# A change to a kernel

A Trainium2 kernel in raw Bass. Each change is traced through the code before it is run; then its result is given, and at the end why.

## The inputs

From the reference program:

~~~python
D_MODEL = 1024
BATCH = 1
SEQ = 512
DEPTH = 2
N_MIXERS = 2
N_SUBLAYERS = 3
ATTN_HEADS = 8
ATTN_HEAD_DIM = D_MODEL // (2 * ATTN_HEADS)
ATTN_V_DIM = 2 * ATTN_HEAD_DIM
Q_BLOCK = 128
NUM_BUCKETS = 32
MAX_DISTANCE = 128
HGRN_EXPAND = 128
HGRN_HEADS = D_MODEL // HGRN_EXPAND
HGRN_FORGET_DIM = HGRN_HEADS * HGRN_EXPAND
HGRN_HEAD_V = D_MODEL // HGRN_HEADS
HGRN_CHUNK = 64
D_FF = 2816
N_ATTN_LAYERS = (DEPTH + 1) // 2
N_HGRN_LAYERS = DEPTH // 2
EPS = 1e-6
DEPTH_2 = 1
GLA_HEADS = 4
GLA_DK = 48
GLA_DV = 96
GLA_GATE_RANK = 16
GLA_GATE_NORM = 16.0
GLA_CHUNK = 64
DSA_HEADS = 6
DSA_DH = 64
IDX_HEADS = 4
IDX_DIM = 32
TOPK_MAX = 256
QUERY_BLOCK = 128
POOL_GROUPS = 4
POOL_GC = 64
POOL_WINDOWS = (2, 4, 8, 16)
REL_BUCKETS = 32
REL_MAX_DIST = 128
GLA_W = GLA_HEADS * GLA_DV
DSA_W = DSA_HEADS * DSA_DH
POOL_W = POOL_GROUPS * POOL_GC
D_MIX = GLA_W + DSA_W + POOL_W
IN_COLS = sum(IN_SIZES)
_drawn_inputs = setup_inputs
def setup_inputs(seed=0):
    out = dict(first_inputs(seed))
    for name, value in second_inputs(seed + 1).items():
        if name != "x":
            out[name + "_2"] = value
    return out
def setup_inputs(seed=0):
    import zlib
    import numpy as np
    out = dict(_drawn_inputs(seed))
    spreads = {}
    factors = {'norm_g': 4.046,
     'attn_q_gain': 8.0,
     'attn_k_gain': 8.0,
     'attn_subln_gain': 8.0,
     'hgrn_out_gain': 25.08,
     'gla_gate_b_2': 18.137,
     'gla_norm_g_2': 22.685,
     'rel_bias_2': 64.0,
     'pool_scale_2': 18.654,
     'norm_g_2': 3.616,
     'gla_gate_w2_2': 3.954}
    for name, (base, spread) in spreads.items():
        noise = np.random.default_rng([zlib.crc32(name.encode()), seed]).standard_normal(out[name].shape)
        drawn = base * np.exp(spread * noise) if base else spread * noise
        out[name] = jnp.asarray(drawn.astype(out[name].dtype))
    for name, factor in factors.items():
        out[name] = (out[name] * factor).astype(out[name].dtype)
    return out
~~~

## The kernel

This version passes the check below. Parts that the changes do not touch are left out, as marked.

~~~python
from contextlib import ExitStack
import concourse.bass as bass
from concourse import mybir
P = 128
T = 512
D = 1024
KD = D // P
TT = T // P
FF = 2816
KF = FF // P
KH = KF // 2
SLOT = KH * P
EPS = 1e-6
HEADS = 8
# ... lines 15 to 17 left out
DH = 6
# ... lines 19 to 75 left out
class Line:
    def __init__(self, eng, own):
        self.eng, self.own, self.count, self.last, self.i, self.per = eng, own, {}, None, None, {}
    def __call__(self, ins, sem=None):
        sem = sem or self.own
        ins.then_inc(sem, 1)
        self.count[sem.name] = self.count.get(sem.name, 0) + 1
        self.last = sem
        return ins
    def value(self, sem):
        n = self.count.get(sem.name, 0)
        per = self.per.get(sem.name, 0)
        return self.i * per + n if self.i is not None and per else n
    def settle(self):
        if self.last is not None:
            self.eng.wait_ge(self.last, self.value(self.last))
# ... lines 92 to 105 left out
def program(nc, x, c, ada_w, ada_b, norm_g, ffn_w_in, ffn_w_down, attn_w_qkv, attn_w_o, attn_q_gain,
# ... lines 107 to 110 left out
    with ctx:
        def sb(name, shape, dt=F32, where=ctx):
            return where.enter_context(nc.sbuf_tensor(name, shape, dt))
        def sem(name):
            return ctx.enter_context(nc.semaphore(name))
        xT = sb("xT", [P, KD, T])
# ... lines 117 to 121 left out
        ada = sb("ada", [P, 4, D])
        ada_sum = sb("ada_sum", [P, D])
        ident = sb("ident", [P, P])
        ones = sb("ones", [P, P])
# ... lines 126 to 129 left out
        cact = sb("cact", [P, KD])
        scale_col = sb("scale_col", [P, KD])
        gate_col = sb("gate_col", [P, KD])
        small = sb("small", [P, 64])
        sumsq = sb("sumsq", [P, T])
        sq = sb("sq", [P, T])
        rstd = sb("rstd", [P, T])
        lnt = sb("lnt", [P, T])
        tmp = sb("tmp", [P, 4, T])
        eight = sb("eight", [P, 3, 8])
        gend = sb("gend", [P, 2, 8])
        ph = ExitStack()
        g_hi = sb("g_hi", [P, KF, T], F32R, ph)
        g_lo = sb("g_lo", [P, KF, T], F32R, ph)
        ph.close()
        ph = ExitStack()
# ... lines 146 to 152 stand in the diff
        ph.close()
        ph = ExitStack()
        aq = sb("aq", [P, 2, T], F32, ph)
# ... lines 156 to 167 left out
        ph = ExitStack()
# ... lines 169 to 179 left out
        on = sb("on", [P, HEADS, T], F32, ph)
# ... lines 181 to 184 left out
        ph = ExitStack()
# ... lines 186 to 199 left out
        spare = ada[:, :, :].rearrange("p a (b n) -> p (a b) n", n=T)
# ... lines 201 to 203 left out
        poolw = sb("poolw", [P, 2, P], F32, ph)
        poolc = sb("poolc", [P, 2, 16], F32, ph)
        w2 = sb("w2", [P, 2, P], F32, ph)
# ... lines 207 to 215 stand in the diff
        hi_ready = sem("hi_ready")
        lo_ready = sem("lo_ready")
        used = sem("used")
# ... lines 219 to 224 left out
        setup2 = sem("setup2")
        const_ready = sem("const_ready")
        ident_ready = sem("ident_ready")
        tables_in = sem("tables_in")
        setup_sw = sem("setup_sw")
# ... lines 230 to 236 stand in the diff
        x_ready = sem("x_ready")
        sq_ready = sem("sq_ready")
        sum_ready = sem("sum_ready")
        rms_ps = sem("rms_ps")
# ... lines 241 to 250 left out
        dve_own = sem("dve_own")
        pool_own = sem("pool_own")
        bias_ps = sem("bias_ps")
        bias_sb = sem("bias_sb")
        bias_out = sem("bias_out")
# ... lines 256 to 330 left out
        eps_c, one_c, nlam_c = small[:, 0:1], small[:, 1:2], small[:, 2:3]
        lb_c, lb1_c = small[:, 8:16], small[:, 16:24]
        subg_c = small[:, 3:4]
        qg_c = small[:, 4:5]
        bank_of = [0, 0]
        ada_v = ada_w.rearrange("l (k p) n -> l k p n", p=P)
# ... lines 337 to 344 left out
        def plus(i, per, base):
            return base if i is None else i * per + base
# ... lines 347 to 349 left out
        def landings(n):
            total = 0
            for m in range(n % 4, n + 1, 4):
                if m >= FIRST["OUT"]:
                    total += 2
                elif m >= FIRST["P2"]:
# ... lines 356 to 360 left out
        def token_rstd(t):
            return small[:, 60 + t:61 + t]
        def final_gain_dve(dve, line, j):
# ... lines 364 to 366 left out
            line(nc.vector.tensor_scalar(tmp[:, j % 2, :], xT[:, j, :], cols[:, 0, 56 + j:57 + j], None, ALU.mult), fin_t)
        def final_turn(pe, j):
# ... lines 369 to 371 left out
            for t in range(TT):
                s = slice(t * P, (t + 1) * P)
                bank = B[4] if j == KD - 1 and t % 2 else B[2 + j % 2]
                last = nc.tensor.transpose(bank[:, s], tmp[:, j % 2, s], ident[:, :])
            last.then_inc(fin_ps, 1)
        def final_copy_act(act, line, j):
            act.wait_ge(fin_ps, j + 1)
            line(nc.scalar.activation(x_rows[:, :, j * P:(j + 1) * P],
# ... lines 380 to 386 stand in the diff
            last.then_inc(rms_ps, 1)
            pe.wait_ge(sq_ready, KD * 8)
            for t in range(TT):
                last = nc.tensor.matmul(B[6][:, t:t + 1], sq[:, t * P:(t + 1) * P], ones[:, 0:1],
                                        start=True, stop=True)
            last.then_inc(rms_ps, 1)
            final_turn(pe, KD - 1)
        def final_source(t, a, b):
            if b == KD:
                return B[3 + t % 2][:, t * P:(t + 1) * P]
            return x_rows[:, t, a * P:b * P]
        def final_act(act, line):
            act.wait_ge(fin_sum, 1)
            line(nc.scalar.activation(small[:, 60:64], small[:, 60:64], ACT.Ln, bias=eps_c, scale=1.0 / D))
            line.settle()
            line(nc.scalar.activation(small[:, 60:64], small[:, 60:64], ACT.Exp, scale=-0.5), rstd_ready)
            line.settle()
            act.wait_ge(fin_ps, KD)
            for t in (0, 2):
                for a, b in FIN:
                    line(nc.scalar.activation(x_rows[:, t, a * P:b * P], final_source(t, a, b), ACT.Copy,
                                              scale=token_rstd(t)), fin_even)
        def final_dve(dve, line):
            dve.wait_ge(rms_ps, 8)
            line(nc.vector.tensor_copy(small[:, 60:64], B[5][:, 0:TT]))
            dve.wait_ge(rms_ps, 9)
            line.settle()
            line(nc.vector.tensor_tensor(small[:, 60:64], small[:, 60:64], B[6][:, 0:TT], ALU.add), fin_sum)
# ... lines 415 to 417 left out
            for t in (1, 3):
                for a, b in FIN:
                    line(nc.vector.tensor_scalar(x_rows[:, t, a * P:b * P], final_source(t, a, b), token_rstd(t), None,
                                                 ALU.mult), fin_odd)
        def first_tile(q, kk):
            return ada_first[:, 8 * q + kk, :]
        def load_ada(pool, q, kk, l, col, i=None):
            pool.wait_ge(ada_used, plus(i, 8, 8 * (q - 1) + kk - 3 if 8 * (q - 2) + kk >= 4 else 8))
            pool.dma_start(ada[:, kk % 4, :], ada_v[l, kk, :, col]).then_inc(ada_landed[kk % 4], 16)
        def ada_loads(pool, q0, parts):
            with pool.Fori(0, parts) as i:
                for kk in range(8):
                    load_ada(pool, q0, kk, q0 // 9, bass.ds(plus(i, D, (q0 % 9) * D), D), i)
# ... lines 431 to 442 left out
        def sibling(h, v, side):
            nb = T >> (v + 1)
            half = totals(h, v).rearrange("p (b two) -> p b two", two=2)[:, :, side:side + 1]
            return half.broadcast_to((P, nb, 1 << v))
# ... lines 447 to 463 left out
        def bias_tiles(act, dst, m, heads):
            src = bass.AP(tensor=bias_dram, offset=m * 8 * P * 640 + P - 1, ap=[[639, P], [P * 640, heads], [1, T]])
# ... lines 466 to 469 left out
        def first_half_hi(act, line, m):
# ... lines 471 to 473 left out
            line(nc.scalar.activation(w_hi[:, n % 2, 0:HALF], raw[:, n % 4, 0:HALF], ACT.Copy), half_hi)
# ... lines 475 to 479 left out
        def weights_pe(pe, n, k, i=None):
            if n in HALVED and i is None:
# ... lines 482 to 487 left out
        def split_hi(act, line, n, i=None):
# ... lines 489 to 504 left out
        def split_lo(dve, line, n, i=None):
# ... lines 506 to 521 left out
        def residual_dve(dve, line, n, j, i=None):
# ... lines 523 to 525 left out
            xj = xT[:, bass.ds(jj, 1), :].rearrange("p a n -> p (a n)") if i is not None else xT[:, j, :]
            gc = gate_col[:, bass.ds(jj, 1)] if i is not None else gate_col[:, j:j + 1]
            line(nc.vector.scalar_tensor_tensor(out=xj, in0=bank[:, :], scalar=gc, in1=xj,
                                                op0=ALU.mult, op1=ALU.add), x_ready)
# ... lines 530 to 535 left out
            dve.wait_ge(sq_ready, line.value(x_ready))
            line(nc.vector.tensor_tensor(sumsq[:, :], sumsq[:, :], sq[:, :], ALU.add), sum_ready)
        def residual_act(act, line, n, count, j, i=None):
            jj = plus(i, 2, j)
            if j == KD - 1:
                nc.scalar.preload_act_table_set("natural_log_exp_and_others")
                split_hi(act, line, n + 2)
            act.wait_ge(x_ready, plus(i, 2, count))
            xj = xT[:, bass.ds(jj, 1), :].rearrange("p a n -> p (a n)") if i is not None else xT[:, j, :]
            line(nc.scalar.activation(sq[:, :], xj, ACT.Square), sq_ready)
# ... lines 546 to 560 left out
        def product_pair(pe, m, banks):
            n = FIRST[NEXT[m]]
            pe.wait_ge(lo_ready, n + 2)
            for k, (xh, xl) in enumerate(H_TILES):
# ... lines 565 to 570 left out
                for b in range(2):
# ... lines 572 to 576 left out
                    elif k == KD // 2 - 1 and b == 0:
# ... lines 578 to 602 left out
                    last = nc.tensor.matmul(o, xh, wl, start=False, stop=(k == KD - 1))
            last.then_inc(used, 1)
        def idle_turns(count):
# ... lines 606 to 626 stand in the diff
                line(nc.scalar.activation(h_hi[:, j, :], tmp[:, j % 4, :], ACT.Identity, bias=shift), hhi_ready)
                if j == 5:
                    first_half_hi(act, line, m)
            if after:
                nc.scalar.preload_act_table(after)
        def norm_dve(dve, line, m):
            if m < 6:
                line(nc.vector.tensor_scalar(scale_col[:, :], mod[:, 24 * m + 8:24 * m + 16], 1.0, None, ALU.add))
# ... lines 635 to 642 left out
            dve.wait_ge(rms_ps, m + 1)
            line(nc.vector.memset(sumsq[:, :], 0.0))
            line.settle()
            dve.wait_ge(rstd_ready, m + 1)
            def lower(j):
                dve.wait_ge(hhi_ready, KD * m + j + 1)
                shift = mod[:, 24 * m + j:24 * m + j + 1] if m < 6 else small[:, 7:8]
                line(nc.vector.scalar_tensor_tensor(out=h_lo[:, j, :], in0=tmp[:, j % 4, :], scalar=shift,
                                                    in1=h_hi[:, j, :].bitcast(F32), op0=ALU.add,
                                                    op1=ALU.subtract), h_ready)
            for j in range(KD):
                if j >= 4:
                    dve.wait_ge(h_ready, KD * m + j - 3)
                line(nc.vector.scalar_tensor_tensor(out=tmp[:, j % 4, :], in0=xT[:, j, :],
# ... lines 657 to 664 left out
        def ffn_pe(pe, name, fidx, q0, parts):
# ... lines 666 to 685 left out
            with pe.Fori(0, KD // 2) as i:
                for s in range(2):
                    pe.wait_ge(x_ready, plus(i, 2, xb + s - 1))
# ... lines 689 to 701 left out
        def ada_pe(pe, q, i=None):
            pe.wait_ge(ada_used, plus(i, 8, 8 * q))
            for j in range(KD):
                col = B[4][:, bass.ds(plus(i, 8, 8 * q + j), 1)] if i is not None else B[4][:, 8 * q + j:8 * q + j + 1]
# ... lines 706 to 736 stand in the diff
                last.then_inc(row_ps, 1)
# ... lines 738 to 744 stand in the diff
                    pe.wait_ge(row_sb, j // 4 + 1)
                row = tmp[0:1, j // 4, (j % 4) * P:(j % 4 + 1) * P]
                last = nc.tensor.matmul(B[4][:, j:j + 1], row, ones[0:1, 0:1], start=True, stop=True)
            last.then_inc(ada_done, 1)
        def ada_dve(dve, line, q, kk, i=None):
            if q == 1:
                dve.wait_ge(first_landed[8 + kk], 16)
                tile = first_tile(1, kk)
            else:
                dve.wait_ge(ada_landed[kk % 4], plus(i, 32, 16 * (2 * (q - 2) + kk // 4 + 1)))
                tile = ada[:, kk % 4, :]
            if kk == 0:
                if q > 1:
                    dve.wait_ge(ada_done, plus(i, 1, q))
                line(nc.vector.tensor_scalar(ada_sum[:, :], tile, cact[:, 0:1], None, ALU.mult), ada_used)
            else:
                dve.wait_ge(ada_used, plus(i, 8, 8 * (q - 1) + kk))
                line(nc.vector.scalar_tensor_tensor(out=ada_sum[:, :], in0=tile, scalar=cact[:, kk:kk + 1],
                                                    in1=ada_sum[:, :], op0=ALU.mult, op1=ALU.add), ada_used)
        def ada_take(dve, line, q0, parts):
# ... lines 765 to 767 left out
            if a < m:
                line(nc.vector.tensor_tensor(mod[:, a:m], B[4][:, a:m], cols[:, 1, a:m], ALU.add))
            if b > P:
                line(nc.vector.tensor_tensor(mod[:, P:b], B[4][:, P:b], cols[:, 0, C_AB:C_AB + b - P], ALU.add))
            line.settle()
        def ffn_act(act, line, name, fidx, parts):
            n0 = FIRST[name]
            def up(n, i, m):
                for s in range(2):
# ... lines 777 to 783 left out
                    line(nc.scalar.activation(sq[:, :], B[2 * s][:, :], ACT.Silu), silu_ready)
                    act.wait_ge(gt_ready, plus(i, 2, f0 + 1))
                    fi = g_hi[:, bass.ds(plus(i, 2, 2 * m + s), 1), :].rearrange("p a n -> p (a n)")
                    line(nc.scalar.activation(fi, tmp[:, s, :], ACT.Copy), ghi_ready)
# ... lines 788 to 797 left out
            line.loop(0, KD // 2 - 1, lambda i: down(n0 + UP, i, 0), ((hi_ready, 4), (sq_ready, 2)))
            down(n0 + UP + 4 * (KD // 2 - 1), None, KD // 2 - 1)
        def ffn_dve(dve, line, name, fidx, q0, parts):
            n0 = FIRST[name]
            def up(n, i, m, with_ada):
                for s in range(2):
                    if m or s:
                        split_lo(dve, line, n + 2 * s + 1, i)
                    if with_ada:
                        for kk in ((0, 1, 2), (5, 6, 7))[s]:
                            ada_dve(dve, line, q0 + m, kk, i)
# ... lines 809 to 812 left out
                    line(nc.vector.tensor_tensor(tmp[:, s, :], sq[:, :], B[2 * s + 1][:, :], ALU.mult), gt_ready)
                    if with_ada:
                        for kk in ((3, 4), ())[s]:
                            ada_dve(dve, line, q0 + m, kk, i)
                    dve.wait_ge(ghi_ready, plus(i, 2, f0 + 1))
                    f = bass.ds(plus(i, 2, 2 * m + s), 1)
# ... lines 819 to 836 left out
            line.loop(0, KD // 2 - 1, lambda i: down(n0 + UP, i, 0), ((lo_ready, 4), (x_ready, 2), (sum_ready, 2)))
            down(n0 + UP + 4 * (KD // 2 - 1), None, KD // 2 - 1)
        def back_pe(pe, name, ybase, tiles, rows_of=None, pair=None, by_tile=False, skip=0):
            xb = KD * RES_OF[name]
            for j in range(skip, KD):
                if j >= 2:
                    pe.wait_ge(x_ready, xb + j - 1)
# ... lines 844 to 914 left out
        def rows_dve(dve, line, base, heads, comps, extra):
            s_t = a_of(comps)
            n = heads * TT
            def maxima(u):
# ... lines 919 to 923 left out
                for cc in range(comps):
                    if comps == 2:
                        bias = toep1[:, h, T - w:T]
                        line(nc.vector.tensor_tensor_reduce(out=s_t[:, u % 3, cc, 0:w],
                                                            in0=score_bank(u, comps, cc)[:, 0:w],
                                                            in1=bias, scale=1.0, scalar=LOW, op0=ALU.add, op1=ALU.max,
                                                            accum_out=m_col(u, cc)))
# ... lines 931 to 1016 left out
        def head_out_dve(dve, line, m, osb, gain, ors, y, gate=None, y1=None):
# ... lines 1018 to 1042 left out
        def attention_pe(pe):
            n0 = FIRST["QKV"]
            def sums(h):
# ... lines 1046 to 1048 left out
                nc.tensor.matmul(B[7][:, :], ones[:, :], osq1[:, :], start=True, stop=True).then_inc(o_ss, 1)
            def aux(b):
# ... lines 1051 to 1053 left out
                if b % 3 < 2:
                    nc.tensor.matmul(B[2][:, :], halves[:, :], sq[:, :], start=True, stop=True).then_inc(headss, 1)
# ... lines 1056 to 1184 left out
        def hgrn_pe(pe):
# ... lines 1186 to 1213 left out
            def sums(h):
# ... lines 1215 to 1217 left out
                nc.tensor.matmul(B[7][:, :], ones[:, :], sq[:, :], start=True, stop=True).then_inc(o_ss, 1)
# ... lines 1219 to 1480 left out
        TURNS = ("wi", ("gv", 0), ("gv", 1), "k0", ("gv", 2), "k1", ("dv", 0), ("dv", 1), ("dv", 2))
# ... lines 1482 to 1488 left out
        END = DSA_AT + 2 * (DH * TT + 3)
# ... lines 1490 to 1514 left out
        def y_act(act, line, m):
# ... lines 1516 to 1519 left out
            line(nc.scalar.activation(y_pair(Y_TILES[m])[0][0:r], y_source(m), ACT.Copy), y_hi)
# ... lines 1521 to 1525 left out
        def out_part(pe, j, ms):
            n = FIRST["OUT"] + j
            if ms[0] == 0:
# ... lines 1529 to 1531 left out
                else:
                    pe.wait_ge(x_ready, KD * RES_OF["OUT"] + j - 1)
# ... lines 1534 to 1546 left out
        def second_pool(pool, line):
# ... lines 1548 to 1567 left out
            for i in range(1, TT):
                pool.wait_ge(ix_a, IH * i)
                line(g.affine_select(out=score_of(i), in_=score_of(i), compare_op=ALU.is_ge, fill=LOW, base=i * P,
                                     pattern=[[-1, (i + 1) * P]], channel_multiplier=1), ix_c)
# ... lines 1572 to 1577 stand in the diff
                pool.wait_ge(gl_a, h + 1)
                am = at2[:, h % 2, :].rearrange("p (t n) -> p t n", n=P)
                line.settle()
                line(g.affine_select(out=am, in_=am, compare_op=ALU.is_ge, fill=0.0, base=0,
# ... lines 1582 to 1584 left out
            for h in range(3, DH):
                pool.wait_ge(S_max, U2 + TT * (h - 2))
                toep_load(h)
        def second_pe(pe):
# ... lines 1589 to 1593 left out
            def value_turn(kind, t):
# ... lines 1595 to 1597 left out
                for c_ in range(TT):
                    s = slice(c_ * P, (c_ + 1) * P)
                    last = t_.transpose(B[4][:, s], tmp[:, m % 2, s], ident[:, :])
                last.then_inc(vt_ps, 1)
            def gate_in():
# ... lines 1603 to 1608 left out
                for c_ in range(TT):
                    last = t_.matmul(B[4][:, 32 * c_:32 * c_ + 32], z["ggate"][GV:P, 0, c_ * P:(c_ + 1) * P],
                                     ident[GV:P, GV:P], start=True, stop=True, tile_position=(GV, 0))
                last.then_inc(vt_ps, 1)
            def scores(n):
# ... lines 1614 to 1619 left out
                r = slice(32 * h, 32 * h + 32)
# ... lines 1621 to 1630 left out
            def keys_turn(t):
                pe.wait_ge(gl_q, t + 1)
                turn_free("k%d" % t)
                for c_ in range(TT):
                    s = slice(c_ * P, (c_ + 1) * P)
                    last = t_.transpose(B[4][:, s], work[:, t, s], ident[:, :])
# ... lines 1637 to 1652 left out
            def gla_scores(h):
                t, r = divmod(h, 2)
                rows_ = slice(64 * r, 64 * r + GK)
# ... lines 1656 to 1660 left out
                for c_ in range(TT):
                    s = slice(c_ * P, (c_ + 1) * P)
                    last = t_.matmul(B[2][:, s], z["gk"][rows_, t, s], z["gq"][rows_, t, s], start=True, stop=True)
                last.then_inc(gl_A, 1)
            def gla_out(h):
                t, r = divmod(h, 2)
                rows_ = slice(64 * r, 64 * r + GK)
# ... lines 1668 to 1681 left out
            def gla_sum(h):
# ... lines 1683 to 1686 left out
                t_.matmul(B[7][:, :], ones[0:GV, :], sq[0:GV, :], start=True, stop=True).then_inc(o_ss, 1)
            def ready(pe, h):
# ... lines 1689 to 1691 left out
                if h % 2 == 0:
                    pe.wait_ge(epi_free, evicted("dk", h // 2))
                    pe.wait_ge(vt_out, turned_at(("dv", h // 2)) if h else turned_at("k1"))
# ... lines 1695 to 1748 left out
        def second_act(act, line):
# ... lines 1750 to 1783 left out
            def relu(n):
# ... lines 1785 to 1788 left out
                line(s_.activation(work[:, 4 + n % 2, 0:(i + 1) * P], B[2 + n % 2][:, 0:(i + 1) * P], ACT.Relu,
                                   scale=32.0 ** -0.5), ix_r)
# ... lines 1791 to 1885 left out
        def second_dve(dve, line):
# ... lines 1887 to 1998 left out
            def states(t):
# ... lines 2000 to 2003 left out
                for ch in range(1, 7):
                    line.settle()
                    line(v_.scalar_tensor_tensor(out=gst[:, ch + 1, :], in0=gst[:, ch, :],
                                                 scalar=gE[:, 0, 64 * ch + 63:64 * ch + 64],
                                                 in1=B[5 + 2 * (ch % 2)][:, (ch // 2) * GV:(ch // 2 + 1) * GV],
                                                 op0=ALU.mult, op1=ALU.add), gl_s if ch == 6 else None)
# ... lines 2010 to 2025 left out
            step = rows_dve(dve, line, U2, DH, 1, ())
            for s in range(END):
# ... lines 2028 to 2040 left out
                for t in range(2):
# ... lines 2042 to 2044 left out
                    elif at == 6:
                        states(t)
                    elif at in (13, 16):
# ... lines 2048 to 2051 left out
                if 0 <= r < TOPK // 8:
                    if not odd:
                        top_max(r)
                    elif r < TOPK // 8 - 1:
# ... lines 2056 to 2079 left out
            for u in range(DH * TT + 3, DH * TT + DRAIN):
# ... lines 2081 to 2085 left out
        def _(sp):
            sp.dma_start(x_rows[:, :, :], x[0].rearrange("(t p) d -> p t d", p=P)).then_inc(setup2, 16)
            def slot(n, k):
                return raw[:, n % 4, 0:k * P].rearrange("p (k n) -> p k n", n=P)
            def load(n, src, i=None, k=KD):
# ... lines 2091 to 2106 stand in the diff
                    k = 1
                if parts > k:
                    with sp.Fori(0, parts - k) as i:
                        up(n0 + 4 * k, i, k, True)
                    k = parts
                with sp.Fori(0, KF // 2 - k) as i:
                    up(n0 + 4 * k, i, k, False)
                with sp.Fori(0, KD // 2) as i:
                    for b in range(4):
                        load(n0 + UP + b, down_v[l, s, b % 2, :, :, bass.ds(plus(i, 2 * P, (b // 2) * P), P)], i, KH)
            def plain(name, view, count, width=None):
                with sp.Fori(0, count // 4) as i:
                    for b in range(4):
                        load(FIRST[name] + b, view[:, :, bass.ds(plus(i, 4 * P, b * P), P)], i)
            feed_forward(*FFN[0])
            with sp.Fori(0, 2) as i:
                for b in range(12):
                    sp.wait_ge(lo_ready, plus(i, 12, FIRST["QKV"] + b - 3))
                    sp.dma_start(slot(b, KD), qkv_v[0][:, :, bass.ds(plus(i, 4 * P, (b % 3) * D + (b // 3) * P), P)])\
# ... lines 2126 to 2129 left out
            for b, (kind, j) in enumerate(HORDER):
                col = HCOL[kind] * D + j * P
# ... lines 2132 to 2135 left out
            for b, (kind, t, pieces) in enumerate(SECOND):
                n = FIRST["P2"] + b
                sp.wait_ge(lo_ready, n - 3)
                for m, (col, width, at) in enumerate(pieces):
                    sp.dma_start(slot(n, KD)[:, :, at:at + width],
                                 in2_v[0][:, :, col:col + width]).then_inc(landed[n % 4], 16)
            for j in range(KD):
                n = FIRST["OUT"] + j
                sp.wait_ge(lo_ready, n - 3)
                sp.dma_start(slot(n, 9)[0:GV, 0:GH, :],
                             w_out_2[0, 0:GH * GV, j * P:(j + 1) * P].rearrange("(k p) n -> p k n", p=GV))\
                    .then_inc(landed[n % 4], 16)
                sp.dma_start(slot(n, 9)[:, GH:9, :],
                             w_out_2[0, GH * GV:, j * P:(j + 1) * P].rearrange("(k p) n -> p k n", p=P))\
                    .then_inc(landed[n % 4], 16)
            for t in range(TT):
                scaled = fin_odd if t % 2 else fin_even
                for half, parts in ((0, 1), (1, 3)):
                    sp.wait_ge(scaled, 3 * (t // 2) + parts)
                    cs = slice(half * T, (half + 1) * T)
                    sp.dma_start(out[0, t * P:(t + 1) * P, cs], x_rows[:, t, cs]).then_inc(out_done[half], 16)
            for half in range(2):
                sp.wait_ge(out_done[half], 16 * TT)
        @block.gpsimd
        def _(pool):
            line = Line(pool, pool_own)
            g = nc.gpsimd
            line(g.memset(ident[:, :], 0.0))
            line.settle()
            line(g.affine_select(out=ident[:, :], in_=ident[:, :], compare_op=ALU.not_equal, fill=1.0, base=0,
# ... lines 2166 to 2179 left out
            small_load(r[92:93, 0:HD], attn_k_gain)
            small_load(table[:, 0:640], bucket_rows, tables_in)
            small_load(table[0:32, 640:648], rel_bias, tables_in)
# ... lines 2183 to 2198 stand in the diff
            second_pool(pool, line)
        @block.scalar
        def _(act):
# ... lines 2202 to 2212 left out
            ada_b_rows = ada_b.rearrange("l (k p) -> (l k) p", p=P)
            small_load(r[96:112, :], ada_b_rows[128:144, :])
            small_load(rows[:, 1, :], ada_b_rows[0:128, :])
# ... lines 2216 to 2247 stand in the diff
            norm_act(act, line, 2, ACT.Silu)
            ffn_act(act, line, "F1", 1, 9)
            norm_act(act, line, 3, ACT.Silu)
            ffn_act(act, line, "F2", 2, 0)
            norm_act(act, line, 4, None)
# ... lines 2253 to 2255 left out
            norm_act(act, line, 5, ACT.Silu)
            ffn_act(act, line, "F3", 3, 0)
            norm_act(act, line, 6, None)
# ... lines 2259 to 2262 left out
        def _(dve):
# ... lines 2264 to 2266 left out
            line(v.memset(table[:, :], NEG))
            line.settle()
            line(v.memset(small[:, :], 0.0), const_ready)
            line(v.memset(ones[:, :], 1.0))
            line(v.memset(halves[:, :], 0.0))
            line(v.memset(sumsq[:, :], 0.0))
# ... lines 2273 to 2275 left out
            line(v.memset(small[:, 0:1], EPS))
            line(v.memset(small[:, 1:2], 1.0))
            line(v.memset(small[:, 7:8], 0.0), const_ready)
            line.settle()
# ... lines 2280 to 2319 stand in the diff
            line(v.reciprocal(small[:, 16:24], small[:, 48:56]))
            line.settle()
            line(v.tensor_scalar(nlam_c, small[:, 56:57], LAMBDA_INIT, None, ALU.subtract))
            line(v.tensor_tensor(small[:, 48:56], small[:, 48:56], small[:, 16:24], ALU.mult))
            line.settle()
# ... lines 2325 to 2334 stand in the diff
            norm_dve(dve, line, 1)
            attention_dve(dve, line)
            back_dve(dve, line, "WO")
# ... lines 2338 to 2351 left out
        def _(pe):
            t = nc.tensor
            pe.wait_ge(ident_ready, 1)
            pe.wait_ge(setup2, 16)
            def turn_x(j):
                if j >= 4:
                    pe.wait_ge(x_ready, j - 3)
                for tt in range(TT):
                    last = t.transpose(B[j % 4][:, tt * P:(tt + 1) * P], x_rows[:, tt, j * P:(j + 1) * P], ident[:, :])
# ... lines 2361 to 2365 left out
            t.transpose(B[7][:, 0:P], rows[:, 0, :], ident[:, :])
            t.transpose(B[7][:, P:2 * P], rows[:, 1, :], ident[:, :]).then_inc(turned, 1)
            for j in range(4, KD):
                turn_x(j)
# ... lines 2370 to 2382 stand in the diff
            norm_pe(pe, 1)
            attention_pe(pe)
            for j in range(2):
                wo_part(pe, j, range(KD - 1, KD))
            back_pe(pe, "WO", HEADS, KD, None, lambda k: (y1_hi[:, k, :], y1_lo[:, k, :]), skip=2)
            norm_pe(pe, 2)
            ffn_pe(pe, "F1", 1, 9, 9)
            norm_pe(pe, 3)
            ffn_pe(pe, "F2", 2, 0, 0)
            norm_pe(pe, 4)
            hgrn_pe(pe)
            back_pe(pe, "HO", HEADS + 1, KD, None, lambda k: (yh_hi[:, k, :], yh_lo[:, k, :]), True)
            norm_pe(pe, 5)
            ffn_pe(pe, "F3", 3, 0, 0)
            norm_pe(pe, 6)
# ... lines 2398 to 2408 left out
def halving_masks():
# ... lines 2410 to 2412 left out
    for v in range(7):
        half = 1 << v
        m[:, v, :] = (s // (2 * half) == t // (2 * half)) & (s % (2 * half) < half) & (t % (2 * half) >= half)
# ... lines 2416 to 2429 left out
def kernel(**inputs):
# ... lines 2431 to 2438 left out
    for name, a in feeds:
        arrays[f"in_{name}"] = a
        args.append(nc.dram_tensor(f"in_{name}", a.shape, _mybir.dt.from_np(a.dtype), kind="ExternalInput").ap())
    args.append(nc.dram_tensor("out_0", (1, T, D), F32, kind="ExternalOutput").ap())
# ... lines 2443 to 2445 left out
~~~

## The check

Each version is built for the chip and then run in the instruction-level simulator with its race detector on. The run must end, and the outputs must be finite and agree with the reference within bounds. A version can fail by a data race, a semaphore race, a deadlock, NaN or inf, wrong values, a read of memory that it has not written, or a refusal by the build. The simulator fills memory that was never written with NaN and refuses most reads of bytes that still belong to an earlier tile. The race detector takes semaphore waits and drains, with what follows from them, as order. Queue order serves between TensorE's matmuls and transposes, except in the row-tile case below; on another engine it does not order a compute instruction's write after an earlier compute instruction's read, whatever the distance. It also counts as data races, when nothing orders them, two engines on one PSUM bank and 32-partition quadrant, reads included; two matmuls from different row tiles of one tiling mode into one bank and quadrant; and two Pool instructions in which different Q7 cores both read or both write the same 16 partitions, the cores being counted from each operand's start partition. A wait on an engine's compute instruction covers its earlier compute instructions. Most reads of SBUF or PSUM bytes last written under another tensor's name are refused, padding included.

## Change 1, to the kernel above

~~~diff
--- before.py
+++ after.py
@@ -146,7 +146,8 @@
         x_rows = sb("x_rows", [P, TT, D], F32, ph)
         ph.close()
         ph = ExitStack()
-        bias_rep0 = sb("bias_rep0", [P, HEADS, 640], F32, ph)
+        sb("x_rows_place", [P, TT, D], F32, ph)
+        bias_rows = sb("bias_rows", [HEADS + DH, 640], F32, ph)
         lamb = sb("lamb", [P, 4, HD], F32, ph)
         table = sb("table", [33, 768], F32, ph)
         ada_first = sb("ada_first", [P, 16, D], F32, ph)
@@ -207,9 +208,9 @@
         y8_hi = sb("y8_hi", [P, T], F32R, ph)
         y8_lo = sb("y8_lo", [P, T], F32R, ph)
         ph.close()
-        bias_rep1 = ada[:, :, :].rearrange("p a n -> p (a n)")[:, 0:DH * 640].rearrange("p (h n) -> p h n", n=640)
         B = [ctx.enter_context(nc.psum_tensor(f"bank{i}", [P, T], F32)) for i in range(8)]
         bias_dram = nc.dram_tensor("bias_scratch", (2, 8, P, 640), F32)
+        bias_line = nc.dram_tensor("bias_lines", (HEADS + DH, 640), F32)
         landed = [sem(f"landed{i}") for i in range(4)]
         first_landed = [sem(f"first_landed{i}") for i in range(16)]
         ada_landed = [sem(f"ada_landed{i}") for i in range(4)]
@@ -230,7 +231,9 @@
         row_ps = sem("row_ps")
         row_sb = sem("row_sb")
         bias_out2 = sem("bias_out2")
-        bias_wt = sem("bias_wt")
+        bias_lines_out = sem("bias_lines_out")
+        tok_ready = sem("tok_ready")
+        diag_ready = sem("diag_ready")
         turned = sem("turned")
         cols_ready = sem("cols_ready")
         x_turned = sem("x_turned")
@@ -380,7 +383,7 @@
                                       B[2 + j % 2][:, :].rearrange("p (t n) -> p t n", n=P), ACT.Copy), fin_cp)
         def final_pe(pe):
             final_turn(pe, KD - 2)
-            pe.wait_ge(sum_ready, (KD - 1) * 8)
+            pe.wait_ge(sum_ready, (KD - 1) * 7)
             for t in range(TT):
                 last = nc.tensor.matmul(B[5][:, t:t + 1], sumsq[:, t * P:(t + 1) * P], ones[:, 0:1], start=True,
                                         stop=True)
@@ -606,21 +609,26 @@
             for _ in range(count):
                 nc.tensor.matmul(B[7][:, 0:P], ones[:, :], ones[:, :], start=True, stop=True)
         def norm_pe(pe, m):
-            pe.wait_ge(sum_ready, (KD - 1) * (m + 1))
+            pe.wait_ge(sum_ready, (KD - 1) * m)
             nc.tensor.matmul(B[5][:, :], ones[:, :], sumsq[:, :], start=True, stop=False)
-            if m:
-                idle_turns(4)
+            idle_turns(4)
             pe.wait_ge(sq_ready, KD * (m + 1))
             nc.tensor.matmul(B[5][:, :], ones[:, :], sq[:, :], start=False, stop=True).then_inc(rms_ps, 1)
-            if 0 < m < 7:
-                idle_turns(14)
-        def norm_act(act, line, m, after):
-            if m == 0:
-                nc.scalar.preload_act_table_set("natural_log_exp_and_others")
+            idle_turns(14)
+        def first_norm_pe(pe):
+            pe.wait_ge(diag_ready, TT)
+            for t in range(TT):
+                s = slice(t * P, (t + 1) * P)
+                last = nc.tensor.matmul(B[5][:, s], ones[:, :], tmp[:, 2, s], start=True, stop=True)
+            last.then_inc(rms_ps, 1)
+        def norm_root_act(act, line, m):
             act.wait_ge(rms_ps, m + 1)
             line(nc.scalar.activation(lnt[:, :], B[5][:, :], ACT.Ln, bias=eps_c, scale=1.0 / D))
             line.settle()
             line(nc.scalar.activation(rstd[:, :], lnt[:, :], ACT.Exp, scale=-0.5), rstd_ready)
+        def norm_act(act, line, m, after):
+            if m:
+                norm_root_act(act, line, m)
             for j in range(KD):
                 act.wait_ge(t_ready, KD * m + j + 1)
                 shift = mod[:, 24 * m + j:24 * m + j + 1] if m < 6 else small[:, 7:8]
@@ -706,31 +714,21 @@
                 last = nc.tensor.matmul(col, ada_sum[:, j * P:(j + 1) * P], ones[:, 0:1], start=True, stop=True)
             last.then_inc(ada_done, 1)
         NBIAS = HEADS + DH
-        def bias_weights(h):
-            return tmp[0:33, :, :].rearrange("p a n -> p (a n)")[:, h * P:(h + 1) * P]
-        def bias_rep(h):
-            return bias_rep0[:, h, :] if h < HEADS else bias_rep1[:, h - HEADS, :]
-        def bias_pe(pe, h):
-            if h == 0:
-                pe.wait_ge(bias_wt, 1)
-                pe.wait_ge(x_ready, KD)
-            if h >= 2:
-                pe.wait_ge(bias_sb, h - 1)
-            nc.tensor.matmul(B[4 + h % 2][:, :], bias_weights(h), table[:, 0:T], start=True, stop=True)
-            nc.tensor.matmul(B[h // 4][:, (h % 4) * P:(h % 4 + 1) * P], bias_weights(h), table[:, T:640],
+        def bias_pe(pe):
+            pe.wait_ge(tables_in, 16 * 4)
+            nc.tensor.matmul(B[4][0:NBIAS, :], table[:, 640:640 + NBIAS], table[:, 0:T], start=True, stop=True)
+            nc.tensor.matmul(B[7][0:NBIAS, 0:P], table[:, 640:640 + NBIAS], table[:, T:640],
                              start=True, stop=True).then_inc(bias_ps, 1)
-        def bias_act(act, line, h):
-            act.wait_ge(bias_ps, h + 1)
-            line(nc.scalar.activation(bias_rep(h)[:, 0:T], B[4 + h % 2][:, :], ACT.Copy), bias_sb)
-        def bias_tails_act(act, line):
-            for g in range(4):
-                h0, n = 4 * g, 4 if g < 3 else 2
-                rep = bias_rep0[:, h0:h0 + n, T:640] if h0 < HEADS else bias_rep1[:, h0 - HEADS:h0 - HEADS + n, T:640]
-                line(nc.scalar.activation(rep, B[g][:, 0:n * P].rearrange("p (h n) -> p h n", n=P), ACT.Copy), bias_sb)
+        def bias_act(act, line):
+            act.wait_ge(bias_ps, 1)
+            line(nc.scalar.activation(bias_rows[:, 0:T], B[4][0:NBIAS, :], ACT.Copy), bias_sb)
+            line(nc.scalar.activation(bias_rows[:, T:640], B[7][0:NBIAS, 0:P], ACT.Copy), bias_sb)
+            act.wait_ge(bias_sb, 2)
+            act.dma_start(bias_line.ap(), bias_rows[:, :]).then_inc(bias_lines_out, 16)
         def ada_first_pe(pe, kk):
             pe.wait_ge(first_landed[kk], 16)
             for half in range(2):
-                last = nc.tensor.matmul(B[6 + half][0:1, :], cact[:, kk:kk + 1],
+                last = nc.tensor.matmul(B[2 + half][0:1, :], cact[:, kk:kk + 1],
                                         first_tile(0, kk)[:, half * T:(half + 1) * T],
                                         start=(kk == 0), stop=(kk == KD - 1))
             if kk == KD - 1:
@@ -738,7 +736,7 @@
         def ada_row_act(act, line):
             act.wait_ge(row_ps, 1)
             for half in range(2):
-                line(nc.scalar.activation(tmp[0:1, half, :], B[6 + half][0:1, :], ACT.Copy), row_sb)
+                line(nc.scalar.activation(tmp[0:1, half, :], B[2 + half][0:1, :], ACT.Copy), row_sb)
         def ada_row_pe(pe):
             for j in range(KD):
                 if j % 4 == 0:
@@ -1572,6 +1570,7 @@
             def toep_load(h):
                 src = bass.AP(tensor=bias_dram, offset=(8 + h) * P * 640 + P - 1, ap=[[639, P], [1, T]])
                 pool.dma_start(toepr[:, h % 3, :], src).then_inc(toep_sw[h % 3], 16)
+            pool.wait_ge(bias_out2, 16 * DH)
             for h in range(3):
                 toep_load(h)
             for h in range(GH):
@@ -2091,16 +2090,20 @@
                 if n >= 4 or i is not None:
                     sp.wait_ge(lo_ready, plus(i, 4, n - 3))
                 sp.dma_start(slot(n, k), src).then_inc(landed[n % 4], 16)
-            for kk in range(KD):
-                for q in range(2):
-                    sp.dma_start(first_tile(q, kk), ada_v[0, kk, :, q * D:(q + 1) * D])\
-                        .then_inc(first_landed[8 * q + kk], 16)
+            def first_tiles(k0, k1):
+                for kk in range(k0, k1):
+                    for q in range(2):
+                        sp.dma_start(first_tile(q, kk), ada_v[0, kk, :, q * D:(q + 1) * D])\
+                            .then_inc(first_landed[8 * q + kk], 16)
+            first_tiles(0, 5)
             def feed_forward(name, l, s, q0, parts):
                 n0 = FIRST[name]
                 def up(n, i, m, with_ada):
                     for b in range(4):
                         col = bass.ds(plus(i, 2 * P, m * 2 * P + (b // 2) * P + (b % 2) * FF), P)
                         load(n + b, up_v[l, s, :, :, col], i)
+                        if n == 0 and i is None and b == 1:
+                            first_tiles(5, KD)
                 k = 0
                 if n0 == 0:
                     up(0, None, 0, True)
@@ -2183,16 +2186,15 @@
             small_load(table[0:32, 648:654], rel_bias_2, tables_in)
             small_load(lamb[:, :, :], attn_lambda[0].rearrange("(a r) d -> a r d", a=1).broadcast_to((P, 4, HD)),
                        tables_in)
-            pool.wait_ge(bias_sb, NBIAS + 4)
             pool.wait_ge(first_landed[15], 16)
-            for h in range(NBIAS):
-                h = (h + HEADS) % NBIAS
-                pool.dma_start(bias_dram.ap()[h // 8, h % 8, :, :], bias_rep(h))\
-                    .then_inc(bias_out if h < HEADS else bias_out2, 16)
-            pool.wait_ge(bias_out2, 16 * DH)
             for kk in range(KD):
                 load_ada(pool, 2, kk, 0, slice(2 * D, 3 * D))
             ada_loads(pool, 3, 6)
+            pool.wait_ge(bias_lines_out, 16)
+            for h in range(NBIAS):
+                row = bass.AP(tensor=bias_line, offset=h * 640, ap=[[0, P], [1, 640]])
+                pool.dma_start(bias_dram.ap()[h // 8, h % 8, :, :], row)\
+                    .then_inc(bias_out if h < HEADS else bias_out2, 16)
             ada_loads(pool, 9, 9)
             hgrn_pool(pool, line)
             pool.wait_ge(used, FIRST["P2"])
@@ -2216,32 +2218,31 @@
             small_load(r[91:92, HD:2 * HD], attn_q_gain)
             small_load(r[92:93, HD:2 * HD], attn_k_gain)
             nc.scalar.preload_act_table(ACT.Silu)
-            def square(j):
-                act.wait_ge(x_ready, j + 1)
-                if j:
-                    act.wait_ge(sum_ready, j)
-                line(s.activation(sq[:, :], xT[:, j, :], ACT.Square), sq_ready)
-            for j in range(4):
-                square(j)
+            act.wait_ge(setup2, 16)
+            for t in range(TT):
+                for half in range(2):
+                    line(s.activation(ada[:, t, half * T:(half + 1) * T], x_rows[:, t, half * T:(half + 1) * T], ACT.Square,
+                                      accum_out=small[:, 24 + 2 * t + half:25 + 2 * t + half]), sq_ready)
             act.wait_ge(cols_ready, 1)
             line(s.activation(cact[:, :], cols[:, 0, C_C:C_C + 8], ACT.Silu), cact_ready)
-            for j in range(4, KD):
-                square(j)
+            nc.scalar.preload_act_table_set("natural_log_exp_and_others")
+            act.wait_ge(tok_ready, 1)
+            for t in range(TT):
+                line(s.activation(tmp[:, 2, t * P:(t + 1) * P], ident[:, :], ACT.Copy, scale=small[:, 32 + t:33 + t]),
+                     diag_ready)
             act.wait_ge(cols_ready, 2)
-            nc.scalar.preload_act_table_set("natural_log_exp_and_others")
             line(s.activation(small[:, 44:46], small[:, 42:44], ACT.Exp), cact_ready)
             line(s.activation(small[:, 48:56], small[:, 8:16], ACT.Exp), cact_ready)
-            for h in range(NBIAS):
-                if h == NBIAS - 2:
-                    ada_row_act(act, line)
-                bias_act(act, line, h)
-            bias_tails_act(act, line)
+            bias_act(act, line)
+            norm_root_act(act, line, 0)
             split_hi(act, line, 0)
             split_hi(act, line, 1)
+            ada_row_act(act, line)
             norm_act(act, line, 0, ACT.Silu)
-            act.wait_ge(bias_out, 16 * HEADS)
+            act.wait_ge(bias_lines_out, 16)
             ffn_act(act, line, "F0", 0, 7)
             norm_act(act, line, 1, None)
+            act.wait_ge(bias_out, 16 * HEADS)
             bias_tiles(act, toep1[:, :, :], 0, HEADS)
             attention_act(act, line)
             back_act(act, line, "WO")
@@ -2280,40 +2281,29 @@
             def take_x(j):
                 dve.wait_ge(x_turned, j + 1)
                 line(v.tensor_copy(xT[:, j, :], B[j % 4][:, :]), x_ready)
-            def add_square(j):
-                if j == KD - 1:
-                    return
-                dve.wait_ge(sq_ready, j + 1)
-                line(v.tensor_tensor(sumsq[:, :], sumsq[:, :], sq[:, :], ALU.add), sum_ready)
-                line.settle()
             for j in range(4):
                 take_x(j)
-                if j:
-                    add_square(j - 1)
             dve.wait_ge(turned, 1)
             line(v.tensor_copy(cols[:, :, :], B[7][:, 0:2 * P].rearrange("p (a n) -> p a n", n=P)), cols_ready)
-            dve.wait_ge(tables_in, 16 * 4)
-            line(v.tensor_copy(tmp[0:33, :, :].rearrange("p a n -> p (a n)")[:, 0:NBIAS * P]
-                               .rearrange("p (h n) -> p h n", n=P),
-                               table[:, 640:640 + NBIAS].rearrange("p (h n) -> p h n", n=1)
-                               .broadcast_to((33, NBIAS, P))), bias_wt)
+            dve.wait_ge(sq_ready, KD)
+            line(v.tensor_tensor(small[:, 32:36], small[:, 24:32:2], small[:, 25:32:2], ALU.add), tok_ready)
             for j in range(4, KD):
                 take_x(j)
-                add_square(j - 1)
+            line.settle()
             line(v.tensor_tensor(lb_c, cols[:, 0, C_LB:C_LB + 8], cols[:, 0, C_LB:C_LB + 8], ALU.subtract))
             line(v.tensor_scalar(qg_c, cols[:, 0, C_QG:C_QG + 1], HD ** -0.5, None, ALU.mult))
             line(v.tensor_scalar(subg_c, cols[:, 0, C_SUB:C_SUB + 1], 1.0 - LAMBDA_INIT, None, ALU.mult))
             for col in (41, 46):
                 line(v.memset(small[:, col:col + 1], 0.0), g_ready)
+            dve.wait_ge(tables_in, 16 * 4)
             for m in range(2):
                 line(v.tensor_tensor(lnt[:, m * HD:(m + 1) * HD], lamb[:, 2 * m, :], lamb[:, 2 * m + 1, :], ALU.mult))
             line.settle()
             line(v.tensor_reduce(small[:, 42:44], lnt[:, 0:2 * HD].rearrange("p (a n) -> p a n", n=HD), AX_X, ALU.add))
             line.settle()
             line(v.memset(small[:, 47:48], 0.0), cols_ready)
-            add_square(KD - 1)
             dve.wait_ge(cact_ready, 1)
-            for kk in range(3):
+            for kk in range(5):
                 ada_dve(dve, line, 1, kk)
             dve.wait_ge(cact_ready, 3)
             line(v.tensor_tensor(small[:, 56:57], small[:, 45:46], small[:, 44:45], ALU.subtract))
@@ -2325,10 +2315,10 @@
             line(v.tensor_tensor(lb_c, small[:, 48:56], small[:, 48:56], ALU.subtract))
             line.settle()
             line(v.tensor_scalar(lb1_c, lb_c, -1.0, 1.0, ALU.mult, ALU.add))
-            for kk in range(3, KD):
-                ada_dve(dve, line, 1, kk)
             split_lo(dve, line, 0)
             split_lo(dve, line, 1)
+            for kk in range(5, KD):
+                ada_dve(dve, line, 1, kk)
             ada_take(dve, line, 0, 2)
             norm_dve(dve, line, 0)
             ffn_dve(dve, line, "F0", 0, 2, 7)
@@ -2370,13 +2360,13 @@
             pe.wait_ge(cact_ready, 1)
             pe.wait_ge(const_ready, 2)
             pe.wait_ge(cols_ready, 1)
+            pe.wait_ge(x_ready, KD)
             for kk in range(KD):
                 ada_first_pe(pe, kk)
-                if kk:
-                    bias_pe(pe, 2 * kk - 2)
-                    bias_pe(pe, 2 * kk - 1)
-            pe.wait_ge(bias_sb, NBIAS)
-            norm_pe(pe, 0)
+                if kk == 0:
+                    bias_pe(pe)
+                elif kk == 2:
+                    first_norm_pe(pe)
             ada_row_pe(pe)
             ada_pe(pe, 1)
             ffn_pe(pe, "F0", 0, 2, 7)
~~~

### Trace

1. The hunks in order.
 - SBUF: `bias_rep0` goes; `x_rows_place` (the size of `x_rows`) and `bias_rows` [14,640] come, in the scope with `lamb`, `table`, `ada_first`.
 - `bias_rep1` (a view of `ada`) goes; DRAM `bias_line` [14,640] comes.
 - Semaphores: `bias_wt` out; `bias_lines_out`, `tok_ready`, `diag_ready` in.
 - `final_pe` waits `sum_ready` at 49; `norm_pe` waits at 7*m.
 - `first_norm_pe` and `norm_root_act` are new; `norm_act` skips the root for m=0.
 - Bias: one matmul pair into B[4], B[7]; two ACT copies; an ACT DMA to `bias_line`; 14 Pool broadcast DMAs into `bias_dram`.
 - The ada row moves from B[6],B[7] to B[2],B[3].
 - Pool: `bias_out2` wait moves into `second_pool`; ada loads come before the bias DMAs.
 - SP: first tiles split 0..4 and 5..7.
 - ACT: squares per token from `x_rows` into `ada`, accumulating in `small[:,24:32]`; diagonals into `tmp[:,2]`.
 - DVE: adds the halves into `small[:,32:36]`; ada q=1 order changes.
 - PE: `x_ready` 8 awaited before the ada matmuls.

2. Counting `sum_ready`. Before, the first norm gave 7 increments by `add_square(0..6)`, then residuals give 7 per layer. Now norm m needs 7*m, and the final one 7*7=49. `norm_pe` runs for m=1..6, and the final norm follows the seventh residual (F0, WO, F1, F2, HO, F3, OUT), so 49 is right. `residual_dve` waits `sq_ready` at `line.value(x_ready)`, which assumes equal counts. `x_ready` in setup is 8; `sq_ready` in setup is now TT*2=8. Same as before. `pe.wait_ge(sq_ready, KD*(m+1))` holds too. Does any left-out line use `sum_ready` with the old count? ACT must not overwrite `sq` before DVE has added it, so a wait on `sum_ready` would be natural in `residual_act`. `residual_act` itself waits only `x_ready`. In `residual_act`, `act.wait_ge(x_ready, plus(i, 2, count))` precedes `Square` into the single `sq`. For j, `x_ready` of j is incremented by DVE after the add of the previous square in DVE order (if residual j-1's sum stands ahead), so `x_ready` covers it, as a wait covers earlier ones. No `sum_ready` count is printed beyond those changed; `line.loop` carries `(sum_ready, 2)` as a per-trip rate only, relative to the count, which Line tracks itself.

3. Line bases in loops. `value` gives `i*per+n`. Counts start lower by 7 for `sum_ready`, tracked by the Line. Nothing fixed depends on it.

4. Space and names. `x_rows` is [P,4,1024] F32, 16384 B; `x_rows_place` the same, so `bias_rows` begins where `bias_rep0` would have been 16384 in. The old `bias_rep0` took 8*640*4=20480 B; the new pair takes 16384+2560=18944, less by 1536. Later buffers slide down by 1536 B but keep above `x_rows`. This keeps `x_rows` readable while `lamb`, `table`, `ada_first` and `bias_rows` are written. Previously `bias_rep0` overlapped `x_rows`. `table`, `lamb` and `ada_first` were already past 20480, so none met `x_rows`. What else might share their bytes? The other scopes (`g_hi`, `g_lo`, each 22*512*4=45056 B) begin at the same base: `g_hi` covers bytes 0..45056, `g_lo` 45056..90112. `bias_rows` at 16384..18944 lies in `g_hi`, first written in F0 by ACT (`ffn_act`). The reader of `bias_rows` is the ACT DMA; `act.wait_ge(bias_lines_out, 16)` stands just before `ffn_act(... "F0")`. That closes it.

5. `ada_first` moved down by 1536 B. Size 16*4096=65536; with `lamb` (4*64*4=1024) and `table` (3072) it spans 18944+4096=23040 to 88576. All lies in `g_hi`/`g_lo`, ending before 90112; formerly ending at exactly 90112. Readers of `ada_first`: PE q=0 and DVE q=1, done before `h_ready`/mods of norm 0; ACT writes `g_hi` after `gt_ready`, from DVE after both. `table` is read by `bias_pe`; ACT waits `bias_ps`. `lamb` is read by DVE earlier. Ordered.

6. `bias_rows` alignment: 14 partitions from 0. B[4][0:14] and B[7][0:14] start at partition 0. The stationary operand is `table[:,640:654]` over K=33, moving 512 and 128. Rows 0..31 of table columns 640:654 come from `rel_bias` and `rel_bias_2`, row 32 from `memset(table, NEG)`. Formerly the weights copied exactly `table[:,640:640+NBIAS]` over 33 partitions, so row 32 had the same value. `tables_in` 64 counts four DMAs (three printed table ones including `lamb`, plus `rel_bias_2`): bucket_rows, rel_bias, rel_bias_2, lamb = 4. The memset precedes via the DMAs on left-out waits; PE also waits `const_ready` 2, which follows the table memset. Good.

7. PSUM banks. B[4] and B[7]: who else? B[7] holds the transposed rows, copied by DVE with `cols_ready` 1; PE waits `cols_ready` 1 before. B[4] next takes `ada_row_pe` columns (PE write) while ACT reads B[4][0:14] in `bias_act`. Is it ordered? `ada_row_pe` waits `row_sb` 1, incremented by `ada_row_act`, after `bias_act` in ACT's queue. A wait covers earlier ACT compute. B[7] is used by `idle_turns` later in norms. Closed. B[5] in `first_norm_pe`: prior readers of B[5]? turns use B[0..3]. ACT reads B[5] with `rms_ps` 1. Next B[5] writer is norm 1 (or the ffn), far later after h_ready. B[2], B[3] for the ada row: DVE reads them in `take_x` j=6,7, with `x_ready` 8 awaited by PE. Good. Next writer of B[2],B[3] is the FFN after `row_sb`. Closed by `ada_row_pe` in PE order.

8. Interleaved accumulation in B[2], B[3] during kk 0..7: bias and norm go to other banks, so no flag clears another's bits.

9. `first_norm_pe` operands: `ones` stationary, `tmp[:,2,s]` = diag(sumsq per token of block t). ones.T@diag gives each column n its token's sum in every partition: B[5][:, t*128+n]. Correct, equal to the column sums of squares. `diag` is F32; `ident` times a per-partition scale: ident off-diagonal 0. `activation(... scale=small[:,32+t])` ACT reads `ident` written by Pool: does ACT wait `ident_ready`? ACT waits `setup2`, `cols_ready` 1, `tok_ready` 1. `cols_ready` comes after DVE waited `turned`, from PE, which waited `ident_ready`. Transitive, so ordered.

10. `accum_out=small[:,24..31]`. Is `small` memset done before? `const_ready` 1 is the memset of `small` by DVE; ACT's wait on it is in left-out lines 2202-2212 perhaps. The squares begin after `act.wait_ge(setup2, 16)`, an SP DMA, which gives no DVE order. Is there a later order? The ACT's writes to `small[:,24:32]` against DVE's `memset(small[:, :], 0.0)`: needs an ACT wait on `const_ready`. The left-out ACT lines issue `small_load` into `rows`, where a memset by DVE might also need waiting; `const_ready` is incremented right after `small` memset, so a consumer of it exists: Pool and ACT small loads fit, since `table`'s memset precedes `const_ready` 1 and the Pool loads to `table`; `r` also wants it. The increment at the `small` memset, not at the table's, covers `small`. Lines are left out; not provable. Also does accumulation begin from zero? The Trainium skill says the accumulator output adds the results along the free dim; write, not add to memory.

11. Columns 24..35 of `small`: free? Printed uses: 0-7, 8-23, 41-56, 60-63. 16:24 for `lb1_c`. 24..35 unseen elsewhere.

12. `ada` as square scratch: [P,4,1024], ACT writes it; Pool then loads `ada` by DMA in `load_ada`, waiting `first_landed[15]` and `ada_used` (q=2, kk=0: 8*(1)+0-3=5 for 8*0+kk>=4 only, else 8). For kk<4, waits `ada_used` 8. `ada_used` 8 comes from `ada_dve` q=1, all kk done by DVE. Is it after ACT's squares? DVE waits `cact_ready` 1, which ACT increments after the squares. So ordered. kk=4: 8*(1)+4-3=9, ordered.

13. `tmp[:,2]` against other users: `ada_row_act` writes tmp[0:1,0:2]; `norm_dve` writes tmp[:, j%4], j=2 after `rstd_ready` 1. `rstd_ready` 1 is after ACT waited `rms_ps` 1, i.e. PE read diag. Ordered. The rows tmp[0:1,0] read by PE in `ada_row_pe`, then DVE writes after `ada_take` waits. Fine.

14. `lnt`: DVE uses `lnt[:,0:128]` for lamb products; ACT writes `lnt` in `norm_root_act` 0. ACT waited `cols_ready` 2, after the reduce. Closed. DVE's `memset(sumsq)` in norm_dve for m=0 after `rms_ps` 1; PE no longer reads sumsq. Fine.

15. Deadlock. `diag_ready` needs `tok_ready`, which needs `sq_ready` 8, x only. PE at kk=2 waits `diag_ready`; kk tiles 0..4 land unconditionally. SP then `load(0)`, `load(1)`, tiles 5..7, `load(2)`, `load(3)`: n<4 and i None, no wait. `bias_act` waits `bias_ps`, issued at kk=0. ACT's `split_hi(0)` and (1) wait weight landings; then `ada_row_act` needs all eight. DVE's first five tiles, `cact_ready` 3, then `split_lo(0)`, then the rest. No cycle. `cact_ready` 3 and `cols_ready` 2 are increments in order. Pool: `bias_lines_out` after `ada_loads(3,6)`. Those need `ada_used` from F0 progress; ACT waits `bias_lines_out` from its own DMA only. `bias_out` then arrives during F0; ACT waits it after norm 1. Good.

16. `ada_used` in `ada_dve` q=2: needs `ada_done` 2. Unchanged. `toep_load` now waits `bias_out2` 96 once. HGRN on Pool precedes. `bias_tiles` for other m? m=0 only with `bias_out`. Good. The `bias_line` broadcast source: [[0,P],[1,640]] legal, sources may repeat. `toep1` bytes versus `bias_tiles`: DMA issued by ACT after norm 1, as before.

17. DVE `small[:,24:32:2]` plus odd: offsets 24,26,28,30 and 25,27,29,31: 4 each, matches t. `line.settle()` follows before other small work. ACT reads tok after `tok_ready`. DVE's `token sums` row: removed `cols` settle: `lb_c` reads `cols`; `line.settle()` waits the last take_x, covering it.

18. Forecast: every changed count and bank closes on printed lines. The riskiest access is the square's `accum_out` into `small` against DVE's memset; `const_ready` exists for it, and no printed line contradicts it. `ada`'s scratch reuse is closed by `cact_ready`. A pass is the likelier end, with a data race as the residue.

Verdict before the run: it passes the check (chance of passing: 73 in 100).

### Result

The version passed the check. It also gave the right result on a Trainium2 chip.

## Why change 1 passed

A near version failed with a data race:

~~~text
RaceCondition: Single-core race (core 0)
WRITE(table) without proper synchronization with prior op WRITE(x_rows) that updates setup2 to 16, but this WRITE only waited on setup2 >= 0. The prior op is SDMA packets on HWDGE queue of SP (qSPDynamicHW) engines 0,1,2,3,4,5,6,7,8,9,10,11,12,13,14,15 (#0 on engine 0).
Prior Instruction I-52 :  SP DMACopy out=[dt.float32@x_rows_set:[[4096, 128], [1024, 4], [1, 1024]]] in=[dt.float32@in_x_set:[[1024, 128], [131072, 4], [1, 1024]]] queue=qSPDynamicHW mode=Copy oob_is_err=True cce_op=AluOpType.bypass single_packet=False ant_dge_precooked=True  update:S[setup2]+=16
[cut]
~~~

From that version to this one:

~~~diff
--- before.py
+++ after.py
@@ -147,4 +147,5 @@
         ph.close()
         ph = ExitStack()
+        sb("x_rows_place", [P, TT, D], F32, ph)
         bias_rows = sb("bias_rows", [HEADS + DH, 640], F32, ph)
         lamb = sb("lamb", [P, 4, HD], F32, ph)
@@ -2221,5 +2222,5 @@
             for t in range(TT):
                 for half in range(2):
-                    line(s.activation(tmp[:, half, :], x_rows[:, t, half * T:(half + 1) * T], ACT.Square,
+                    line(s.activation(ada[:, t, half * T:(half + 1) * T], x_rows[:, t, half * T:(half + 1) * T], ACT.Square,
                                       accum_out=small[:, 24 + 2 * t + half:25 + 2 * t + half]), sq_ready)
             act.wait_ge(cols_ready, 1)
@@ -2239,4 +2240,5 @@
             ada_row_act(act, line)
             norm_act(act, line, 0, ACT.Silu)
+            act.wait_ge(bias_lines_out, 16)
             ffn_act(act, line, "F0", 0, 7)
             norm_act(act, line, 1, None)
~~~

The easiest break is the removal of `bias_rep0`, whose 8*640*4 = 20480 bytes also kept `lamb`, `table` and `ada_first` beyond `x_rows` (4*1024*4 = 16384 bytes) in the old kernel. `bias_rows` takes only 2560 bytes. The line `sb("x_rows_place", [P, TT, D], F32, ph)` reserves 16384 bytes first, so `bias_rows` occupies 16384 to 18944, `lamb` ends at 19968 and `table` at 23040, all clear of the loading `x_rows`.

The near version lacks that line. There `table` covers 3584 to 6656, inside `x_rows`. The message names WRITE(table) against the SP copy into `x_rows`, with only `setup2 >= 0` waited on. The writer is likely the DVE `line(v.memset(table[:, :], NEG))`; the cut message does not print it. By the message the write does not wait for the SP copy, and no printed line issues a write to `table` from the SP queue. The deciding rule is the checker's: two writes to the same bytes from different queues need an order given by semaphore waits or drains. It comes from the stated check and the message; the byte counts come from the code.

The other freed risk, `g_hi` reusing the bytes of `bias_rows`, is closed by `act.wait_ge(bias_lines_out, 16)` before `ffn_act(act, line, "F0", 0, 7)`. Its absence alone was not run.

The trace in hindsight. The forecast was right. Step 4 decided it: it recounted 16384+2560 = 18944 against 20480 and found the later buffers still above `x_rows`. It spoke of keeping `x_rows` readable; the near version's message shows a write against a write, over the same bytes. Step 10 rested on left-out lines for ACT's wait on `const_ready` before `accum_out` writes `small`; the pass settles that doubt for the checker, since its race detector reported nothing. Step 2 also leaned on unseen lines, and step 13 on the unseen waits in `ada_take`; the pass answers both for the checker. Step 18 ranked `accum_out` as riskiest, whereas the near version broke on placement.

To carry over. When a change shrinks or removes a buffer at the start of a reused SBUF scope, add up the new byte ranges and check whether a later buffer now lies over data that another queue is still writing.
